# A change to a kernel

A Trainium2 kernel in raw Bass. Each change is traced through the code before it is run; then its result is given, and at the end why.

## The inputs

From the reference program:

~~~python
D_MODEL = 1024
BATCH = 1
SEQ = 512
DEPTH = 2
GRID_W = 64
CTX_LEN = 256
N_EVEN = (DEPTH + 1) // 2
N_ODD = DEPTH // 2
EPS = 1e-6
ML_HEADS = 4
ML_DK = 64
ML_DV = 128
ML_CHUNK = 64
SC_WIDTH = D_MODEL // 2
CONV_K = 3
HYB_SIZES = (ML_HEADS * ML_DK, ML_HEADS * ML_DK, ML_HEADS * ML_DV, ML_HEADS * ML_DV, 4 * ML_HEADS, SC_WIDTH, SC_WIDTH, SC_WIDTH)
HYB_IN = sum(HYB_SIZES)
HYB_OUT = ML_HEADS * ML_DV + SC_WIDTH
ATT_HEADS = 16
KV_HEADS = 4
HEAD_DIM = 64
ATT_IN = (ATT_HEADS + 2 * KV_HEADS) * HEAD_DIM
Q_BLOCK = 128
ROPE_THETA = 10000.0
MLP_HIDDEN = 4 * D_MODEL
D_MIX = D_MODEL
D_POOL = D_MIX // 2
D_SGU = D_MIX // 2
POOL_WINDOWS = (2, 4, 8, 16)
N_POOL_GROUPS = len(POOL_WINDOWS)
POOL_GROUP_DIM = D_POOL // N_POOL_GROUPS
CHUNK = 128
SGU_HEADS = 4
SGU_HEAD_DIM = D_SGU // SGU_HEADS
D_IN = D_POOL + 2 * D_SGU
D_FF = 2816
CONV_WIDTH = 3
N_MOD = 6
DEEPNORM_ALPHA = (2.0 * DEPTH) ** 0.25
DEEPNORM_BETA = (8.0 * DEPTH) ** -0.25
LN_EPS = 1e-5
def setup_inputs(seed=0):
    out = dict(first_inputs(seed))
    for name, value in second_inputs(seed + 1).items():
        if name != "x":
            out[name + "_2"] = value
    return out
def setup_inputs(seed=0):
    import zlib
    import numpy as np
    out = dict(_drawn_inputs(seed))
    spreads = {}
    factors = {'mlstm_norm_g': 4.865, 'q_norm_g': 8.0, 'k_norm_g': 8.0}
    for name, (base, spread) in spreads.items():
        noise = np.random.default_rng([zlib.crc32(name.encode()), seed]).standard_normal(out[name].shape)
        drawn = base * np.exp(spread * noise) if base else spread * noise
        out[name] = __import__('jax').numpy.asarray(drawn.astype(out[name].dtype))
    for name, factor in factors.items():
        out[name] = (out[name] * factor).astype(out[name].dtype)
    return out
~~~

## The kernel

This version passes the check below. Parts that the changes do not touch are left out, as marked.

~~~python
from contextlib import ExitStack
import numpy as np
import concourse.bass as bass
from concourse import mybir
ALU = mybir.AluOpType
ACT = mybir.ActivationFunctionType
AX = mybir.AxisListType
F32 = mybir.dt.float32
F32R = mybir.dt.float32r
P = 128
D = 1024
KD = D // P
NC, NX = 256, 512
NT = NC + NX
TT = NT // P
MH, DK, DV = 4, 64, 128
SCW = 512
HID = 4096
AH, KVH, HD = 16, 4, 64
# ... lines 20 to 26 left out
GW = 36
PADW = NT + 4
N_HYB, N_OUT, N_MLP, N_ATT, N_MIX = 25, 8, 64, 12, 12
# ... lines 30 to 33 left out
T_ATT = T_MLP0 + N_MLP
T_AOUT = T_ATT + N_ATT
T_MLP1 = T_AOUT + N_OUT
T_S = T_MLP1 + N_MLP
# ... lines 38 to 52 left out
C_ID, C_ONE, C_BD, C_ROT, C_MF, C_MB, C_TRI, C_RC = [P * i for i in range(8)]
CON_N = 7 * P + 64
class At:
    def __init__(self, c, i=None, s=0):
        self.c, self.i, self.s = c, i, s
    def __add__(self, n):
        return At(self.c + n, self.i, self.s)
    def __mod__(self, n):
        assert self.i is None or self.s % n == 0
        return self.c % n
    def __floordiv__(self, n):
        assert self.i is None or self.s % n == 0
        return At(self.c // n, self.i, self.s // n)
    def times(self, n):
        return At(self.c * n, self.i, self.s * n)
    def value(self):
        return self.c if self.i is None else self.i * self.s + self.c
    def positive(self):
        assert self.i is None or self.c > 0, "a loop's first wait would be for nothing"
        return self.c > 0
def wait(eng, sem, at):
    if not isinstance(at, At):
        at = At(at)
    if at.positive():
        eng.wait_ge(sem, at.value())
def build(nc, xin, cvec, wstream, adaw, firstw, vecs_d, consts_d, rope_d, poolw_d, sguw_d, rows_d, out):
    ctx = ExitStack()
    with ctx:
        def sb(name, shape, dt=F32, where=ctx):
            return where.enter_context(nc.sbuf_tensor(name, shape, dt))
        def sem(name):
            return ctx.enter_context(nc.semaphore(name))
        X = sb("X", [P, KD, NT])
# ... lines 86 to 92 left out
        VEC = sb("VEC", [P, VEC_N])
        CON = sb("CON", [P, CON_N])
# ... lines 95 to 97 left out
        GAIN = sb("GAIN", [P, 2, 2, 2, KD])
        OFFS = sb("OFFS", [P, 2, KD])
        LNA = sb("LNA", [P, 4, KD])
        SQ = sb("SQ", [P, 2, NT])
        T = sb("T", [P, 2, PADW])
        RS = sb("RS", [P, NT])
        ACOL = sb("ACOL", [P, TT, GW])
        small = sb("small", [P, 56])
        RCOL = small[:, 32:56]
        ident = CON[:, C_ID:C_ID + P]
        ones = CON[:, C_ONE:C_ONE + P]
        blockones = CON[:, C_BD:C_BD + P]
        rotate = CON[:, C_ROT:C_ROT + P]
# ... lines 111 to 127 left out
        DN = sb("DN", [P, 2, TT], where=hyb)
# ... lines 129 to 136 left out
        p1.close()
        p2 = ExitStack()
        mixa = [sb("mixa_hi", [P, 4, NT], F32R, p2), sb("mixa_lo", [P, 4, NT], F32R, p2)]
        mixb = [sb("mixb_hi", [P, 4, NT], F32R, p2), sb("mixb_lo", [P, 4, NT], F32R, p2)]
        p2.close()
        hyb.close()
        MD, PD, KW, HT = X[:, 0, :], X[:, 1, :], (X[:, 2, :], X[:, 3, :]), [X[:, 4 + h, :] for h in range(MH)]
        p4 = ExitStack()
        h1 = [sb("h1_hi", [P, KD, NT], F32R, p4), sb("h1_lo", [P, KD, NT], F32R, p4)]
        hid0 = [sb("hid0_hi", [P, CH, NT], F32R, p4), sb("hid0_lo", [P, CH, NT], F32R, p4)]
        p4.close()
        att = ExitStack()
        AQ = sb("AQ", [P, 8, NX], where=att)
# ... lines 150 to 160 stand in the diff
        PR = sb("PR", [P, 4, NT], where=p6)
        PT = sb("PT", [P, 2, 2 * TT, 2, P], where=p6)
        RZ = sb("RZ", [P, NX], where=p6)
        AO = sb("AO", [P, NX], where=p6)
        NM = sb("NM", [P, 64], where=p6)
        ZS = sb("ZS", [P, 64], where=p6)
        ZR = sb("ZR", [P, 64], where=p6)
        p6.close()
        att.close()
        p7 = ExitStack()
        h3 = [sb("h3_hi", [P, KD, NX], F32R, p7), sb("h3_lo", [P, KD, NX], F32R, p7)]
        hid1 = [sb("hid1_hi", [P, CH, NX], F32R, p7), sb("hid1_lo", [P, CH, NX], F32R, p7)]
# ... lines 173 to 178 left out
        PA = sb("PA", [P, SGH, PAD + NX], where=p9)
        PS = sb("PS", [P, 2, PAD + NX], where=p9)
# ... lines 181 to 193 left out
        B4 = ctx.enter_context(nc.psum_tensor("B4", [P, 1024], F32))
        B6 = ctx.enter_context(nc.psum_tensor("B6", [P, 1024], F32))
        SB = (G[0], G[1], B4)
        def turned_at(n, part):
            return B6[:, 0:NX] if part == 0 else SB[(2 * n + 1) % 3][:, NX * (part - 1):NX * part]
        def ps(bank, a, b):
            return bank[:, NC + a:NC + b]
        first_in = [sem(f"first_in{i}") for i in range(N_FIRST // 3)]
        col_sigmoid, col_silu, first_done = map(sem, ("col_sigmoid", "col_silu", "first_done"))
        w_raw = [sem(f"w_raw{i}") for i in range(4)]
        ada_raw = [sem(f"ada_raw{i}") for i in range(2)]
        const_in, c2_in = map(sem, ("const_in", "c2_in"))
        x_in = [sem(f"x_in{i}") for i in range(2)]
        c_in, small_in, late_in, out_dma = map(sem, ("c_in", "small_in", "late_in", "out_dma"))
        w_hi, w_lo, tile_done = map(sem, ("w_hi", "w_lo", "tile_done"))
        tile_free = [sem(f"tile_free{i}") for i in range(2)]
        ada_used, silu_done, silu_ready = map(sem, ("ada_used", "silu_done", "silu_ready"))
        cb_free, mods, vlink = map(sem, ("cb_free", "mods", "vlink"))
        src_ready, hid_ready = map(sem, ("src_ready", "hid_ready"))
        sq_ready, acc_used, std_ready, rstd_ready, nt_ready, nhi_ready = map(
            sem, ("sq_ready", "acc_used", "std_ready", "rstd_ready", "nt_ready", "nhi_ready"))
        col_done, spread_done, var_ready, ln_f_ready = map(sem, ("col_done", "spread_done", "var_ready", "ln_f_ready"))
        gate_step, turned, turn_used = map(sem, ("gate_step", "turned", "turn_used"))
        x_back = [sem(f"x_back{i}") for i in range(2)]
        cu_done, acol_ps, acol_ready = map(sem, ("cu_done", "acol_ps", "acol_ready"))
        wb_args, wb_ready, bp_ready, qs_clear = map(sem, ("wb_args", "wb_ready", "bp_ready", "qs_clear"))
        k_turned, kw_ready, cloc_done, st_ready = map(sem, ("k_turned", "kw_ready", "cloc_done", "st_ready"))
        m_ps, md_ready, e_ready, d_ready, qs_ready = map(sem, ("m_ps", "md_ready", "e_ready", "d_ready", "qs_ready"))
        sc_done, sh_ready, p_ready, pv_done, den_ready, num_used = map(
            sem, ("sc_done", "sh_ready", "p_ready", "pv_done", "den_ready", "num_used"))
        hsq_ready, hsum_ready, hstd_ready, hrstd_ready, hscaled, ht_turned, so_ready, mix_ready = map(
# ... lines 225 to 232 stand in the diff
        az_ready, az_done, az_used, apv_used = map(sem, ("az_ready", "az_done", "az_used", "apv_used"))
        ln_hi_ready, ln_x_ready, ln_t_ready = map(sem, ("ln_hi_ready", "ln_x_ready", "ln_t_ready"))
        pooled, pool_done, v_turned, v_turn_used = map(sem, ("pooled", "pool_done", "v_turned", "v_turn_used"))
        v_var, v_std, v_normed, tri_ready, gated_ps, gated_ready, mix_hi, gate_hi = map(
            sem, ("v_var", "v_std", "v_normed", "tri_ready", "gated_ps", "gated_ready", "mix_hi", "gate_hi"))
        e_sq, e_acc, e_a_done, e_a_used, e_col, e_var, e_std, e_rstd, e_spread = map(
            sem, ("e_sq", "e_acc", "e_a_done", "e_a_used", "e_col", "e_var", "e_std", "e_rstd", "e_spread"))
        e_t, e_hi, e_src, x_up = map(sem, ("e_t", "e_hi", "e_src", "x_up"))
        ffconv0, ffconv, ffgelu, ffhi = map(sem, ("ffconv0", "ffconv", "ffgelu", "ffhi"))
        FULL, LAT = (0, NT), (NC, NT)
        def parts(rng):
            return [(0, NC), (NC, NT)] if rng == FULL else [(NC, NT)]
# ... lines 245 to 251 left out
        def freed(eng, t):
            wait(eng, tile_free[t % 2], t // 2 + 1)
# ... lines 254 to 260 left out
        def blk(i):
            return slice(P * i, P * (i + 1))
        def place(bank, k, parts_=slice(0, P)):
            at = 512 * (k // 3) + (DV + 1) * (k % 3)
            return bank[parts_, at:at + DV + 1]
# ... lines 266 to 272 left out
        def _(sp):
            sp.dma_start(VEC[:, :], vecs_d).then_inc(small_in, 16)
            for v in range(2):
                sp.dma_start(CB[:, v, :], cvec[v]).then_inc(c_in, 16)
            for n in range(0, N_FIRST, 3):
                sp.dma_start(FIRST[:, n:n + 3, :], firstw[:, n:n + 3, :]).then_inc(first_in[n // 3], 16)
                if n == 0:
                    sp.dma_start(X[:, 0:4, :], xin[:, 0:4, :]).then_inc(x_in[0], 16)
                if n == 3:
                    sp.dma_start(CON[:, :], consts_d).then_inc(const_in, 16)
                    sp.dma_start(X[:, 4:8, :], xin[:, 4:8, :]).then_inc(x_in[1], 16)
            def load(t):
                wait(sp, tile_done, t + -3)
                s = t % 4
                sp.dma_start(Wraw[:, s, :], wstream[bass.ds(t.value(), 1), :, :].rearrange("a p n -> p (a n)")
                             if t.i is not None else wstream[unit(t.c)]).then_inc(w_raw[s], 16)
            def stream(a, b):
                n = (b - a) // 4
                if n > 1:
                    with sp.Fori(0, n) as i:
                        for j in range(4):
                            load(At(a + j, i, 4))
                for u in range(a + (4 * n if n > 1 else 0), b):
                    load(At(u))
            for u in range(4):
                load(At(u))
            for u in range(4, N_HYB + 3):
                load(At(u))
            sp.wait_ge(pv_done, 2 * MH)
            sp.dma_start(X[:, 0:4, :], xin[:, 0:4, :]).then_inc(x_back[0], 16)
            for u in range(N_HYB + 3, T_HOUT + 6):
                load(At(u))
            sp.wait_ge(src_ready, 8 * S_MIX + 8)
            sp.dma_start(X[:, 4:8, :], xin[:, 4:8, :]).then_inc(x_back[1], 16)
# ... lines 307 to 313 stand in the diff
                sp.wait_ge(src_ready, 8 * s_set(l, 0) + 8)
                sp.dma_start(POW[:, :, :], poolw_d[l]).then_inc(late_in, 16)
                sp.dma_start(SW[:, :, :], sguw_d[l]).then_inc(late_in, 16)
                sp.dma_start(ROW[:, :, :], rows_d[l]).then_inc(late_in, 16)
                stream(t0 + 4, t0 + N_S)
            for p in range(2):
                for k in range(KD):
                    sp.wait_ge(ln_x_ready, KD * p + k + 1)
                    sp.dma_start(out[:, k, cols(p)], X[:, k, NC + 256 * p:NC + 256 * (p + 1)]).then_inc(out_dma, 16)
            sp.wait_ge(out_dma, 2 * 16 * KD)
        @block.gpsimd
        def _(pool):
            def load(n):
                wait(pool, ada_used, n + -(N_FIRST + 1))
                pool.dma_start(Araw[:, n % 2, :], adaw[bass.ds(n.value(), 1), :, :].rearrange("a p n -> p (a n)")
                               if n.i is not None else adaw[n.c]).then_inc(ada_raw[n % 2], 16)
            for n in range(2):
                load(At(N_FIRST + n))
            with pool.Fori(0, (2 * ADA - N_FIRST - 2) // 2) as i:
                for j in range(2):
                    load(At(N_FIRST + 2 + j, i, 2))
            pool.wait_ge(cb_free, 1)
            pool.dma_start(CB[:, 0, :], cvec[2]).then_inc(c2_in, 16)
            with pool.Fori(0, ADA) as i:
                for j in range(2):
                    load(At(2 * ADA + j, i, 2))
        @block.tensor
        def _(pe):
            def product(t, src, rng, kt=KD):
                wait(pe, w_lo, t + 1)
                wait(pe, tile_free[t % 2], t // 2)
                s = t % 4
                for a, b in parts(rng):
                    for k in range(kt):
                        hi, lo = src(k)
                        wh, wl = Whi[:, s, k * P:(k + 1) * P], Wlo[:, s, k * P:(k + 1) * P]
                        o = ps(G[t % 2], a, b)
# ... lines 351 to 354 left out
            def first_products(t, src, rng, sem, at, kt=KD, between=None, order=None):
                lag = 3 if rng == FULL else 4
                for n in range(kt + lag):
                    if between is not None:
                        between(n)
                    for e, nth in ((0, n), (1, n - lag)):
# ... lines 361 to 365 left out
                        if nth == 0:
                            wait(pe, w_lo, u + 1)
                            wait(pe, tile_free[u % 2], u // 2)
                        if e == 0:
                            pe.wait_ge(sem, (at + (nth + 1)).value())
                        hi, lo = src(k)
                        wh, wl = Whi[:, s, k * P:(k + 1) * P], Wlo[:, s, k * P:(k + 1) * P]
                        for a, b in parts(rng):
                            o = ps(G[u % 2], a, b)
# ... lines 375 to 438 left out
            def edge_end(e, t0, src, kt):
                for p in range(2):
                    for j in range(4):
                        t = At(t0 + j)
                        if p == 0:
                            wait(pe, w_lo, t + 1)
                            if j < 2:
                                wait(pe, tile_free[t % 2], t // 2)
                            else:
                                pe.wait_ge(e_a_used, 4 * e + j - 1)
                        elif j >= 2:
                            wait(pe, tile_free[t % 2], t // 2)
# ... lines 451 to 457 left out
            def edge_start(e, t0, src, sset):
                for p in range(2):
                    for k in range(KD):
                        for u in range(2):
                            t = At(t0 + u)
                            if k == 0:
# ... lines 464 to 466 left out
                                else:
                                    wait(pe, tile_free[t % 2], t // 2)
# ... lines 469 to 480 left out
            def turn(n, first, count):
                freed(pe, At(5 + n if n < 4 else T_ATT + n - 4))
                wait(pe, turn_used, n)
# ... lines 484 to 521 left out
            def gate_columns():
# ... lines 523 to 527 left out
                for d in range(2):
                    for h in range(MH):
                        sel = ident[0:GW, 32 * d + h:32 * d + h + 1].to_broadcast([GW, P])
                        at = 2 * TT * GW + TT * (MH * d + h)
# ... lines 532 to 544 left out
            def chunk_states(j, d):
                pe.wait_ge(kw_ready, 2 * j + 2)
                pe.wait_ge(turn_used, 2 * j + 2)
# ... lines 548 to 572 left out
            def scores(h):
                kb = DK * (h % 2)
                if h == 0:
                    pe.wait_ge(turn_used, 4)
                else:
                    pe.wait_ge(num_used, 2 * h)
                for i in range(TT):
                    last = pe.matmul(B6[:, NC + P * i:NC + P * (i + 1)], HK[kb:kb + DK, h // 2, blk(i)],
                                     HQ[kb:kb + DK, h // 2, blk(i)], start=True, stop=True)
                last.then_inc(sc_done, 1)
            def numerators(q):
# ... lines 584 to 589 left out
                for i in range(TT):
                    k = WALK[d].index(i)
                    last = pe.matmul(place(B6, i), PD[:, blk(i)], HV[:, i, h, :], start=True, stop=(k == 0))
                    if k > 0:
                        last = pe.matmul(place(B6, i), QS[:, h % 2, blk(i)], ST[:, d, k - 1, :], start=False, stop=True)
                last.then_inc(pv_done, 1)
            def turn_head(h):
                pe.wait_ge(hscaled, h + 1)
                wait(pe, mix_ready, h)
                for i in range(TT):
                    last = pe.transpose(B4[:, NC + P * i:NC + P * (i + 1)], HT[h][:, blk(i)], ident)
                last.then_inc(ht_turned, 1)
            for t in range(2, N_HYB):
                product(At(t), src, FULL)
# ... lines 604 to 624 left out
                if k < 3 or k == 7:
                    return mixa[0][:, min(k, 3), :], mixa[1][:, min(k, 3), :]
                return mixb[0][:, k - 3, :], mixb[1][:, k - 3, :]
            def last_head(n):
                if n == 2:
                    turn_head(MH - 1)
            first_products(At(T_HOUT), mixed, FULL, src_ready, At(8 * S_MIX), between=last_head, order=HOUT_K)
            for m in range(2, KD):
                product(At(T_HOUT + m), mixed, FULL)
            norm_stats(1, FULL)
            mlp(T_MLP0, h1, hid0, FULL, S_N1, H_M0)
            norm_stats(2, FULL)
            src = tiles(h2)
# ... lines 638 to 646 stand in the diff
                for qt in range(4):
                    col = 8 * (n - 2) + 2 * qt
# ... lines 649 to 665 stand in the diff
                    first_products(At(T_ATT), src, FULL, src_ready, At(8 * S_N2))
                elif t > 1:
# ... lines 668 to 683 stand in the diff
                if n == 0:
                    pe.wait_ge(tile_free[0], (T_AOUT + 1) // 2)
                    pe.wait_ge(tile_free[1], T_AOUT // 2)
                if n == 1:
                    pe.wait_ge(qk_std, 3)
                wait(pe, aexp_done, 2 * n - 1)
                wait(pe, at_used_act, 2 * n - 2)
                wait(pe, at_used_dve, n - 1)
                for a, b in ((0, 512), (512, NT)):
                    for e in range(2):
                        kb = HD * e
                        last = pe.matmul(SB[(2 * n + e) % 3][:, a:b], AQ[kb:kb + HD, j, qt * P:(qt + 1) * P],
                                         AK[kb:kb + HD, j // 4, a:b], start=True, stop=True)
                        if b == NT:
                            last.then_inc(as_done, 1)
            def turn_probs(n, part):
                pe.wait_ge(aexp_done, 2 * n + (1 if part == 0 else 2))
                if part == 0:
                    if n == 0:
                        pe.wait_ge(qk_ready, 10)
# ... lines 704 to 706 left out
                for u in range(4):
                    e, i = divmod(4 * part + u, TT)
                    last = pe.transpose(o[:, u * P:(u + 1) * P], PR[:, (2 * n + e) % 4, i * P:(i + 1) * P], ident)
                last.then_inc(at_done, 1)
            def spread_sums(j):
                pe.wait_ge(az_ready, j + 1)
                pe.wait_ge(at_used_act, 2 * min(4 * j + 4, 2 * AH - 1) + 1)
                for qt in range(4):
                    for e in range(2):
                        col = 8 * j + 2 * qt + e
                        last = pe.matmul(B6[HD * e:HD * (e + 1), qt * P:(qt + 1) * P],
                                         ZR[:, col:col + 1].to_broadcast([P, HD]), ident, start=True, stop=True)
                last.then_inc(az_done, 1)
            def attend(r, i):
# ... lines 721 to 726 left out
                for e in range(2):
                    g = 2 * (j // 4) + e
                    last = pe.matmul(B6[HD * e:HD * (e + 1), 512 + 2 * P * half:512 + 2 * P * (half + 1)],
                                     AV[:, i, g * HD:(g + 1) * HD], PT[:, r % 2, TT * e + i, :, :],
# ... lines 731 to 755 left out
            for l in range(2):
                t0 = T_S + l * N_S
                src = latent(hs)
                def pool_product(g):
                    pe.wait_ge(pooled, 4 * l + g + 1)
                    if g == 0:
                        pe.wait_ge(late_in, 16 + 48 * (l + 1))
# ... lines 763 to 819 left out
        def _(act):
# ... lines 821 to 827 left out
            def square(n, k, rng):
# ... lines 829 to 831 left out
                dst = RS if k == 0 else SQ[:, k % 2, :]
                act.activation(dst[:, a:b], X[:, k, a:b], ACT.Square).then_inc(sq_ready, 1)
# ... lines 834 to 838 left out
            def norm(n, rng, par, which):
                deviation(n, rng)
                dst = (h0, h1, h2, h3)[n]
# ... lines 842 to 849 left out
            def mlp(t0, hid, rng, h0_, after, edge=None):
                a0, b0 = rng
                off = 0 if rng == FULL else NC
                def chunk(i, c0, last=False):
                    for j in range(CH):
# ... lines 855 to 858 left out
                        act.activation(T[:, j % 2, a0:b0], g, ACT.Relu).then_inc(tile_free[t % 2], 1)
# ... lines 860 to 878 left out
            def edge_square(e, p, k):
# ... lines 880 to 884 left out
                dst = RS[:, c] if k == 0 else SQ[:, k % 2, c]
                act.activation(dst, X[:, k, NC + c.start:NC + c.stop], ACT.Square).then_inc(e_sq, 1)
# ... lines 887 to 938 left out
            def ln_upper(e):
                l, which = divmod(e - 1, 2)
                def upper(p, k):
                    act.wait_ge(e_t, 16 * e + 8 * p + k + 1)
                    scale, bias = GAIN[:, l, 1, which, k:k + 1], OFFS[:, which, k:k + 1]
                    x = X[:, k, NC + 256 * p:NC + 256 * (p + 1)]
                    act.activation(hs[0][:, k, cols(p)], x, ACT.Identity, scale=scale, bias=bias).then_inc(e_hi, 1)
# ... lines 946 to 950 left out
                    act.activation(SQ[:, k % 2, cols(p)], x, ACT.Identity, scale=scale, bias=bias).then_inc(e_hi, 1)
# ... lines 952 to 964 left out
            for v in range(2):
                act.activation(SQ[:, v, 0:NT], CB[:, v, 0:NT], ACT.Sigmoid).then_inc(silu_done, 1)
# ... lines 967 to 978 left out
            def columns():
# ... lines 980 to 984 left out
                act.activation(STAB[:, :, :], B4[:, TT * GW:2 * TT * GW].rearrange("p (i g) -> p i g", g=GW), ACT.Exp,
                               scale=-1.0).then_inc(acol_ready, 1)
            def keep_scores(h):
# ... lines 988 to 990 left out
                act.activation(SH[:, :], ps(B6, 0, NT), ACT.Copy, scale=DK ** -0.5).then_inc(sh_ready, 1)
# ... lines 992 to 1009 left out
            def forward_part(q):
                act.wait_ge(den_ready, q + 1)
                for i in range(TT):
                    last = act.activation(HT[q // 2][:, blk(i)], place(B6, i)[:, 0:DV], ACT.Copy,
                                          scale=DN[:, 0, i:i + 1])
                last.then_inc(num_used, 1)
            def head_square(h):
                act.wait_ge(num_used, 2 * h + 2)
                wait(act, hsum_ready, h)
                act.activation(RS[:, :], HT[h], ACT.Square).then_inc(hsq_ready, 1)
# ... lines 1020 to 1023 left out
            for t in range(N_HYB):
                evac(At(t))
                g = ps(G[t % 2], a, b)
                if t == 0:
# ... lines 1028 to 1030 left out
                    act.activation(rows[1][0:GW, :], g[64:64 + GW, :], ACT.Identity,
                                   bias=VEC[64:64 + GW, gb:gb + 1]).then_inc(tile_free[0], 1)
                    act.wait_ge(tile_free[0], 1)
                    act.activation(rows[2][0:GW, :], rows[1][0:GW, :], ACT.Abs).then_inc(gate_step, 1)
                    act.wait_ge(gate_step, 2)
                    act.activation(rows[2][0:GW, :], rows[2][0:GW, :], ACT.Exp, scale=-1.0).then_inc(gate_step, 1)
                    act.wait_ge(gate_step, 3)
                    act.activation(rows[2][0:GW, :], rows[2][0:GW, :], ACT.Ln, bias=1.0).then_inc(gate_step, 1)
                elif t < 3:
                    act.activation(HQ[:, t - 1, :], g, ACT.Copy).then_inc(tile_free[t % 2], 1)
                elif t < 5:
                    act.activation(HK[:, t - 3, :], g, ACT.Copy).then_inc(tile_free[t % 2], 1)
                elif t < 9:
                    n = t - 5
                    wait(act, turned, n - 1)
                    act.activation(T[:, n % 2, 0:NT], g, ACT.Copy).then_inc(tile_free[t % 2], 1)
                elif t < 17 and t % 2 == 1:
                    n = (t - 9) // 2
                    wait(act, cu_done, n - 1)
                    act.activation(SQ[:, n % 2, 0:NT], g, ACT.Copy).then_inc(tile_free[1], 1)
                elif t >= 21:
# ... lines 1052 to 1054 left out
                    act.activation(SQ[:, h % 2, 0:NT], g, ACT.Sigmoid).then_inc(tile_free[t % 2], 1)
# ... lines 1056 to 1077 left out
            for m in range(KD):
                split_hi(At(T_HOUT + m + 2))
                if m:
                    freed(act, At(T_HOUT + m - 1))
                    square(1, m - 1, FULL)
            freed(act, At(T_HOUT + KD - 1))
            square(1, KD - 1, FULL)
            norm(1, FULL, 0, 1)
            def last_chunk(k):
                square(2, k, FULL)
# ... lines 1088 to 1092 left out
            mlp(T_MLP0, hid0, FULL, H_M0, last_chunk)
            act.wait_ge(mods, 3)
            norm(2, FULL, 1, 0)
            for t in range(N_ATT):
                evac(At(T_ATT + t))
                g = G[(T_ATT + t) % 2]
                if t < 2:
                    n = 4 + t
                    wait(act, turned, n - 1)
                    act.activation(T[:, n % 2, 0:NT], ps(g, 0, NT), ACT.Copy).then_inc(
                        tile_free[(T_ATT + t) % 2], 1)
                else:
                    n = t - 2
                    a, b = FULL if t < 4 else LAT
                    if n < 2:
                        act.wait_ge(turned, 6)
                    elif n < 4:
                        wait(act, qk_n, n - 1)
                    else:
                        wait(act, qk_ready, n - 1)
                    if n < 2:
                        act.activation(T[:, n % 2, a:b], ps(g, a, b), ACT.Copy).then_inc(
                            tile_free[(T_ATT + t) % 2], 1)
                        freed(act, At(T_ATT + t))
                        wait(act, qk_stat, n - 1)
                        act.activation(SQ[:, n % 2, a:b], T[:, n % 2, a:b], ACT.Square).then_inc(qk_sq, 1)
                    else:
                        wait(act, qk_stat, n - 1)
                        act.activation(SQ[:, n % 2, a:b], ps(g, a, b), ACT.Square).then_inc(qk_sq, 1)
                        act.wait_ge(qg_ready, 1)
# ... lines 1123 to 1132 stand in the diff
                           bias=VEC[:, VEC_AT["eps"]:VEC_AT["eps"] + 1]).then_inc(qk_std, 1)
            def weigh(e):
                act.wait_ge(amax_ready, e + 1)
                if e >= 4:
                    n = (e - 4) // 2
                    act.wait_ge(at_done, 3 * n + 2 + e % 2)
                act.activation(PR[:, e % 4, :], SB[e % 3][:, 0:NT], ACT.Exp, bias=NM[:, e:e + 1],
                               scale=QR[:, e:e + 1], accum_out=ZS[:, e:e + 1]).then_inc(aexp_done, 1)
            def keep_sums(j):
                act.wait_ge(az_done, j + 1)
                wait(act, apv_used, j)
                act.activation(RZ[:, :], B6[:, 0:NX], ACT.Copy).then_inc(az_used, 1)
            def attended_upper(j):
# ... lines 1146 to 1167 left out
            def enter(k):
                if k == 0:
                    act.wait_ge(mods, 4)
                act.activation(T[:, k % 2, 0:NX], X[:, k, NC:NT], ACT.Identity, scale=GAIN[:, 0, 0, 0, k:k + 1],
                               bias=MOD[:, 0, 0, k:k + 1]).then_inc(ln_f_ready, 1)
                act.activation(hs[0][:, k, :], X[:, k, NC:NT], ACT.Identity, scale=GAIN[:, 0, 0, 0, k:k + 1],
                               bias=MOD[:, 0, 0, k:k + 1]).then_inc(ln_hi_ready, 1)
            mlp(T_MLP1, hid1, LAT, H_M1, enter, edge=0)
            for l in range(2):
                t0 = T_S + l * N_S
                def pooled_upper(g):
                    act.wait_ge(pool_done, 4 * l + g + 1)
                    pscale = VEC_AT["pool_scale"] + 4 * l + g
                    act.activation(ms[0][:, g, :], B6[:, 512 * (g % 2):512 * (g % 2) + NX], ACT.Copy,
                                   scale=VEC[:, pscale:pscale + 1]).then_inc(mix_hi, 1)
# ... lines 1183 to 1185 left out
                for t in range(N_MIX):
                    evac(At(t0 + t))
                    g = half(G[(t0 + t) % 2]) if l == 1 and t < 2 else ps(G[(t0 + t) % 2], NC, NT)
                    free = tile_free[(t0 + t) % 2]
# ... lines 1190 to 1197 left out
                    if t == 5:
                        act.wait_ge(v_var, l + 1)
                        act.activation(small[:, 24:28], small[:, 16:24].rearrange("p (c s) -> p c s", s=2)[:, :, 1],
                                       ACT.Sqrt, bias=VEC[:, VEC_AT["ln_eps"]:VEC_AT["ln_eps"] + 1]).then_inc(v_std, 1)
# ... lines 1202 to 1211 left out
                for c0, n_up in ((0, CH), (1, CH), (2, NF - 2 * CH)):
                    for j in range(n_up):
# ... lines 1214 to 1217 left out
                        act.activation(GP[:, j % 2, 2:2 + NX], g, ACT.Copy).then_inc(tile_free[t % 2], 1)
# ... lines 1219 to 1224 left out
                        act.activation(hid2[0][:, j, :], SQ[:, j % 2, 0:NX], ACT.Copy).then_inc(ffhi, 1)
# ... lines 1226 to 1231 left out
        def _(dve):
            links = [0]
            def link(ins):
                links[0] += 1
                ins.then_inc(vlink, 1)
                dve.wait_ge(vlink, links[0])
# ... lines 1238 to 1254 left out
            def vec(name, n=0, w=1):
                return VEC[:, VEC_AT[name] + n:VEC_AT[name] + n + w]
# ... lines 1257 to 1266 left out
            def add_squares(n, k, rng, total=False):
# ... lines 1268 to 1274 left out
                dve.tensor_tensor(RS[:, a:b], RS[:, a:b], SQ[:, k % 2, a:b], ALU.add).then_inc(acc_used, 1)
            def norm(n, rng, par, which):
                off = 0 if n < 3 else NC
                dst = (h0, h1, h2, h3)[n]
                c0, c1 = rng[0] // P, rng[1] // P
                dve.wait_ge(std_ready, n + 1)
                dve.reciprocal(RCOL[:, c0:c1], RCOL[:, c0:c1]).then_inc(rstd_ready, 1)
# ... lines 1282 to 1303 left out
            def add_residual(t, m, rng, par, gate):
# ... lines 1305 to 1310 left out
                last.then_inc(tile_free[t % 2], 1)
# ... lines 1312 to 1351 left out
            def edge(e, t0, gate, middle, shift, lower, more=True):
                l = max(e - 1, 0) // 2
                def add(p, k):
# ... lines 1355 to 1364 left out
                    dve.tensor_tensor(RS[:, c], RS[:, c], SQ[:, k % 2, c], ALU.add).then_inc(e_acc, 1)
# ... lines 1366 to 1376 left out
                def moments(p):
# ... lines 1378 to 1390 left out
                    else:
                        dve.reciprocal(rc(0), rc(0)).then_inc(e_rstd, 1)
                for m in range(4):
# ... lines 1394 to 1397 left out
                    dve.scalar_tensor_tensor(out=X[:, m, NC:NT], in0=ps(G[t % 2], NC, NT), scalar=gate(m),
                                             in1=X[:, m, NC:NT], op0=ALU.mult, op1=ALU.add).then_inc(tile_free[t % 2], 1)
# ... lines 1400 to 1477 left out
            for v in range(2):
                dve.wait_ge(silu_done, 2 * v + 2)
                dve.tensor_tensor(CB[:, v, 0:NT], CB[:, v, 0:NT], SQ[:, v, 0:NT], ALU.mult).then_inc(silu_ready, 1)
# ... lines 1481 to 1617 left out
            for t in range(N_HYB):
# ... lines 1619 to 1632 left out
                if 6 <= t < 10:
                    n = t - 6
                    dve.wait_ge(turned, n + 1)
                    dve.tensor_copy(HV[:, :, n, 0:DV],
                                    B6[:, 0:NT].rearrange("p (i c) -> p i c", c=P)).then_inc(turn_used, 1)
# ... lines 1638 to 1642 left out
                if 9 <= t < 17 and t % 2 == 0:
# ... lines 1644 to 1649 left out
                    dve.tensor_tensor(T[:, 0, 1:1 + NC], SQ[:, j % 2, 0:NC], ps(g, 0, NC), ALU.mult)
                    link(dve.tensor_tensor(T[:, 0, 3 + NC:3 + NT], SQ[:, j % 2, NC:NT], ps(g, NC, NT), ALU.mult))
                    dve.sem_inc(tile_free[t % 2], 1)
                    dve.sem_inc(cu_done, 1)
                    y = CY[:, j, 1:771]
                    link(dve.tensor_scalar(y, T[:, 0, 0:770], vec("conv_w", j), None, ALU.mult))
                    for k in (1, 2):
                        link(dve.scalar_tensor_tensor(out=y, in0=T[:, 0, k:k + 770], scalar=vec("conv_w", 4 * k + j),
                                                      in1=y, op0=ALU.mult, op1=ALU.add))
                if 17 <= t < 21:
                    j = t - 17
                    dve.wait_ge(tile_done, t + 1)
                    dve.tensor_tensor(CY[:, j, 1:1 + NC], CY[:, j, 1:1 + NC], ps(g, 0, NC), ALU.mult)
                    link(dve.tensor_tensor(CY[:, j, 3 + NC:3 + NT], CY[:, j, 3 + NC:3 + NT], ps(g, NC, NT), ALU.mult))
                    dve.sem_inc(tile_free[t % 2], 1)
# ... lines 1665 to 1694 left out
            for m in range(KD):
                if m % 4 == 0:
                    dve.wait_ge(x_back[m // 4], 16)
                add_residual(At(T_HOUT + m), m, FULL, 0, 2)
                if m:
                    add_squares(1, m - 1, FULL)
            add_squares(1, KD - 1, FULL)
            norm(1, FULL, 0, 1)
            def next_mods(m):
                if m == 5:
                    dve.wait_ge(ada_used, 2 * ADA - N_FIRST)
                    dve.sem_inc(cb_free, 1)
                    add_bias(1, 1, 2, 0, ADA)
                    gains(1, 1, 0, 2)
                    gains(1, 1, 1, 2)
                    dve.sem_inc(mods, 1)
            mlp(T_MLP0, hid0, FULL, H_M0, 0, 1, 1, 2, next_mods, lambda k: add_squares(2, k, FULL))
            dve.wait_ge(silu_done, 6)
            dve.tensor_tensor(CB[:, 0, 0:NT], CB[:, 0, 0:NT], T[:, 0, 0:NT], ALU.mult).then_inc(silu_ready, 1)
# ... lines 1714 to 1737 stand in the diff
                if 1 <= t < 3:
                    n = 4 + t - 1
# ... lines 1740 to 1758 stand in the diff
                link(dve.tensor_reduce(NM[:, e:e + 1], SB[e % 3][:, 0:NT], AX.X, ALU.max, negate=True))
                dve.tensor_tensor(NM[:, e:e + 1], NM[:, e:e + 1], QR[:, e:e + 1], ALU.mult).then_inc(amax_ready, 1)
            def invert_sums(j):
                dve.wait_ge(aexp_done, 8 * j + 8)
                dve.reciprocal(ZR[:, 8 * j:8 * j + 8], ZS[:, 8 * j:8 * j + 8]).then_inc(az_ready, 1)
            def attended(j):
                dve.wait_ge(apv_done, 2 * j + 2)
                dve.wait_ge(az_used, j + 1)
                wait(dve, src_ready, 8 * S_AO + j)
                wait(dve, ao_hi_ready, j)
                dve.tensor_tensor(AO[:, :], B6[:, NX:2 * NX], RZ[:, :], ALU.mult).then_inc(apv_used, 1)
            def attended_lower(j):
                dve.wait_ge(ao_hi_ready, j + 1)
                dve.tensor_tensor(ao[1][:, j, :], AO[:, :], ao[0][:, j, :].bitcast(F32),
# ... lines 1773 to 1778 stand in the diff
                    top(2 * n + 3)
                if n % 2 == 0:
                    wait(dve, apv_done, n // 2 - 1)
                dve.wait_ge(at_done, 3 * n + 3)
                dve.tensor_copy(PT[:, n // 2 % 2, 8:12, n % 2, :],
                                turned_at(n, 2).rearrange("p (i t) -> p i t", t=P)).then_inc(at_used_dve, 1)
                if n % 4 == 3:
                    invert_sums(n // 4)
                if n % 4 == 1 and n > 4:
                    attended(n // 4 - 1)
                if n % 4 == 2 and n > 4:
                    attended_lower(n // 4 - 1)
# ... lines 1791 to 1797 left out
            def fold_norm(n, lng, lnb, ln, nxt, which):
                if nxt is not None:
                    scale1, shift = GAIN[:, nxt, 0, which, :], MOD[:, nxt, 0, 24 * which:24 * which + 8]
                    link(dve.tensor_tensor(GAIN[:, n // 2, 1, n % 2, :], scale1, vec(lng, 8 * ln, 8), ALU.mult))
                    link(dve.tensor_tensor(OFFS[:, n % 2, :], scale1, vec(lnb, 8 * ln, 8), ALU.mult))
                    link(dve.tensor_tensor(OFFS[:, n % 2, :], OFFS[:, n % 2, :], shift, ALU.add))
                f = ALPHA if nxt is not None else 1.0
                link(dve.tensor_scalar(LNA[:, 0, :], vec(lng, 8 * ln, 8), f, None, ALU.mult))
                link(dve.tensor_scalar(LNA[:, 1, :], vec(lnb, 8 * ln, 8), f, None, ALU.mult))
            def enter(k):
# ... lines 1808 to 1811 left out
                dve.tensor_scalar(X[:, k, NC:NT], X[:, k, NC:NT], ALPHA, None, ALU.mult)
# ... lines 1813 to 1822 left out
            for l in range(2):
                t0 = T_S + l * N_S
                def pool_tokens(g, w):
                    freed(dve, At(t0 + 4 + g))
                    src_ = PA[:, g, :]
                    for e in range(g + 1):
                        link(dve.tensor_tensor(PS[:, e % 2, PAD:], src_[:, PAD:], src_[:, PAD - 2 ** e:PAD + NX - 2 ** e],
                                               ALU.add))
                        src_ = PS[:, e % 2, :]
# ... lines 1832 to 1834 left out
                    link(dve.scalar_tensor_tensor(out=po, in0=src_[:, PAD:], scalar=1.0 / w, in1=PA[:, g, PAD:],
                                                  op0=ALU.mult, op1=ALU.subtract))
                    link(dve.tensor_tensor(small[:, 0:16], src_[:, PAD:PAD + 16], CON[:, C_RC + 16 * g:C_RC + 16 * (g + 1)],
                                           ALU.mult))
                    dve.tensor_tensor(po[:, 0:16], small[:, 0:16], PA[:, g, PAD:PAD + 16], ALU.subtract).then_inc(pooled, 1)
                def pooled_lower(g):
                    dve.wait_ge(mix_hi, 4 * l + g + 1)
                    dve.scalar_tensor_tensor(out=ms[1][:, g, :], in0=B6[:, 512 * (g % 2):512 * (g % 2) + NX],
                                             scalar=vec("pool_scale", 4 * l + g), in1=ms[0][:, g, :].bitcast(F32),
# ... lines 1844 to 1860 left out
                for t in range(N_MIX):
                    split_lo(At(t0 + t + 2))
                    if t == 0:
# ... lines 1864 to 1866 left out
                        dve.wait_ge(late_in, 16 + 48 * (l + 1))
# ... lines 1868 to 1870 left out
                    if 1 <= t < 5:
                        n = 4 * l + t - 1
                        dve.wait_ge(v_turned, n + 1)
                        dve.tensor_copy(VT[:, :, (t - 1) * P:t * P],
                                        B6[:, 0:NX].rearrange("p (i c) -> p i c", c=P)).then_inc(v_turn_used, 1)
# ... lines 1876 to 1929 left out
                for c0, n_up in ((0, CH), (1, CH), (2, NF - 2 * CH)):
                    for j in range(n_up):
# ... lines 1932 to 1957 left out
                        dve.tensor_tensor(SQ[:, j % 2, 0:NX], T[:, j % 2, 0:NX],
                                          half(g) if c0 == 0 and j == 0 else ps(g, NC, NT),
                                          ALU.mult).then_inc(tile_free[(t + 1) % 2], 1)
# ... lines 1961 to 1964 left out
                    if c0 < 2:
                        for m in range(KD):
# ... lines 1967 to 1971 left out
                            dve.scalar_tensor_tensor(out=X[:, m, NC:NT], in0=ps(G[t % 2], NC, NT),
                                                     scalar=MOD[:, l, 0, 40 + m:41 + m], in1=X[:, m, NC:NT],
                                                     op0=ALU.mult, op1=ALU.add).then_inc(tile_free[t % 2], 1)
# ... lines 1975 to 1987 left out
def pack(x):
# ... lines 1989 to 2003 left out
    at = np.cumsum([0, 256, 256, 512, 512, 16, 512, 512, 512])
# ... lines 2005 to 2090 left out
~~~

## The check

Each version is built for the chip and then run in the instruction-level simulator with its race detector on. The run must end, and the outputs must be finite and agree with the reference within bounds. A version can fail by a data race, a semaphore race, a deadlock, NaN or inf, wrong values, a read of memory that it has not written, or a refusal by the build. The simulator fills memory that was never written with NaN and refuses most reads of bytes that still belong to an earlier tile.

## Change 1, to the kernel above

~~~diff
--- before.py
+++ after.py
@@ -150,11 +150,13 @@
         AK = sb("AK", [P, 2, NT], where=att)
         AV = sb("AV", [P, TT, KVH * HD], where=att)
         QR = sb("QR", [P, 64], where=att)
+        KR = sb("KR", [P, 2, 2 * TT], where=att)
         p5 = ExitStack()
         h2 = [sb("h2_hi", [P, KD, NT], F32R, p5), sb("h2_lo", [P, KD, NT], F32R, p5)]
         ROPE = sb("ROPE", [P, 2, NX], where=p5)
         QN = sb("QN", [P, 2, NT], where=p5)
         RT = sb("RT", [P, NX], where=p5)
+        SWAP = sb("SWAP", [P, 2, NX], where=p5)
         p5.close()
         p6 = ExitStack()
         ao = [sb("ao_hi", [P, KD, NX], F32R, p6), sb("ao_lo", [P, KD, NX], F32R, p6)]
@@ -225,8 +227,9 @@
             sem, ("hsq_ready", "hsum_ready", "hstd_ready", "hrstd_ready", "hscaled", "ht_turned", "so_ready", "mix_ready"))
         chi_ready, hhi_ready = map(sem, ("chi_ready", "hhi_ready"))
         hsq2_ready, hidhi_ready = map(sem, ("hsq2_ready", "hidhi_ready"))
-        qk_sq, qk_stat, qk_std, qk_n, rot_done, qk_ready, qr_ready, qg_ready = map(
-            sem, ("qk_sq", "qk_stat", "qk_std", "qk_n", "rot_done", "qk_ready", "qr_ready", "qg_ready"))
+        qk_sq, qk_stat, qk_std, qk_n, swapped, qk_ready, qr_ready, qg_ready, kr_ready, k_spread_done = map(
+            sem, ("qk_sq", "qk_stat", "qk_std", "qk_n", "swapped", "qk_ready", "qr_ready", "qg_ready", "kr_ready",
+                  "k_spread_done"))
         as_done, amax_ready, aexp_done, at_done, at_used_act, at_used_dve, apv_done, ao_hi_ready = map(
             sem, ("as_done", "amax_ready", "aexp_done", "at_done", "at_used_act", "at_used_dve", "apv_done",
                   "ao_hi_ready"))
@@ -307,7 +310,20 @@
             stream(T_HOUT + 6, T_ATT + 4)
             sp.wait_ge(src_ready, 8 * S_N2 + 1)
             sp.dma_start(ROPE[:, :, :], rope_d).then_inc(late_in, 16)
-            stream(T_ATT + 4, T_S)
+            def swap_halves(n):
+                if n < 2:
+                    sp.wait_ge(qk_n, n + 1)
+                else:
+                    sp.wait_ge(tile_free[(T_ATT + 2 + n) % 2], (T_ATT + 2 + n) // 2 + 1)
+                wait(sp, qk_ready, n - 1)
+                x_ = (QN if n < 2 else T)[:, n % 2, NC:NT]
+                for g in range(0, P, 16):
+                    sp.dma_start(SWAP[g:g + 16, n % 2, :], x_[g ^ 16:(g ^ 16) + 16, :]).then_inc(swapped, 16)
+            for t in range(4, N_ATT + 3):
+                load(At(T_ATT + t))
+                for n in {7: (0,), 8: (1, 2), 9: (3, 4)}.get(t, (t - 5,) if t > 9 else ()):
+                    swap_halves(n)
+            stream(T_ATT + N_ATT + 3, T_S)
             for l in range(2):
                 t0 = T_S + l * N_S
                 stream(t0, t0 + 4)
@@ -638,9 +654,21 @@
             def k_stats(n):
                 pe.wait_ge(qk_sq, n + 1)
                 wait(pe, qk_std, n)
-                for a, b in parts(FULL):
-                    last = pe.matmul(ps(B4, a, b), blockones, SQ[:, n % 2, a:b], start=True, stop=True)
+                for i in range(TT):
+                    at = 64 + 2 * TT * n + 2 * i
+                    last = pe.matmul(B4[:, at:at + 2], SQ[:, n % 2, blk(i)], blockones[:, 0:P:HD], start=True, stop=True)
                 last.then_inc(qk_stat, 1)
+            def k_spread(n):
+                pe.wait_ge(kr_ready, n + 1)
+                if n == 0:
+                    pe.wait_ge(turn_used, 6)
+                wait(pe, qk_n, n)
+                for i in range(TT):
+                    for e in range(2):
+                        last = pe.matmul(ps(B6, i * P, (i + 1) * P)[HD * e:HD * (e + 1), :],
+                                         KR[:, n, 2 * i + e:2 * i + e + 1].to_broadcast([P, HD]), ident, start=True,
+                                         stop=True)
+                last.then_inc(k_spread_done, 1)
             def q_stats(n):
                 pe.wait_ge(qk_sq, n + 1)
                 pe.wait_ge(qk_std, 2)
@@ -649,17 +677,6 @@
                     last = pe.matmul(B4[:, col:col + 2], SQ[:, n % 2, NC + qt * P:NC + (qt + 1) * P],
                                      blockones[:, 0:P:HD], start=True, stop=True)
                 last.then_inc(qk_stat, 1)
-            def qk_rotate(n):
-                if n < 2:
-                    pe.wait_ge(qk_n, n + 1)
-                else:
-                    freed(pe, At(T_ATT + 2 + n))
-                wait(pe, qk_ready, n - 1)
-                if n == 0:
-                    pe.wait_ge(turn_used, 6)
-                src_ = QN if n < 2 else T
-                pe.matmul(B6[:, NX * (n % 2):NX * (n % 2 + 1)], rotate, src_[:, n % 2, NC:NT], start=True,
-                          stop=True).then_inc(rot_done, 1)
             for t in range(N_ATT):
                 rng = FULL if t < 4 else LAT
                 if t == 0:
@@ -668,16 +685,13 @@
                     product(At(T_ATT + t), src, rng)
                 if 1 <= t < 3:
                     turn(4 + t - 1, 0, TT)
+                if 4 <= t < 6:
+                    k_spread(t - 4)
                 if 3 <= t < 5:
                     k_stats(t - 3)
                 if t >= 5:
                     q_stats(t - 3)
-                if 4 <= t < 6:
-                    qk_rotate(t - 4)
-                if t >= 5:
-                    qk_rotate(t - 3)
             q_stats(9)
-            qk_rotate(9)
             def scores_of(n):
                 j, qt = n // 4, n % 4
                 pe.wait_ge(qk_ready, j + 3)
@@ -1123,10 +1137,9 @@
                         act.activation(T[:, n % 2, a:b], ps(g, a, b), ACT.Copy, scale=small[:, 0:1]).then_inc(
                             tile_free[(T_ATT + t) % 2], 1)
                     if 1 <= n < 3:
-                        a, b = FULL
                         act.wait_ge(qk_stat, n)
-                        wait(act, qk_n, n - 1)
-                        act.activation(RS[:, a:b], ps(B4, a, b), ACT.Sqrt, scale=1.0 / HD,
+                        at = 64 + 2 * TT * (n - 1)
+                        act.activation(KR[:, n - 1, :], B4[:, at:at + 2 * TT], ACT.Sqrt, scale=1.0 / HD,
                                        bias=VEC[:, VEC_AT["eps"]:VEC_AT["eps"] + 1]).then_inc(qk_std, 1)
             act.wait_ge(qk_stat, 10)
             act.activation(QR[:, :], B4[:, 0:64], ACT.Sqrt, scale=1.0 / HD,
@@ -1714,24 +1727,31 @@
             dve.tensor_tensor(CB[:, 0, NT:D], CB[:, 0, NT:D], T[:, 1, 0:D - NT], ALU.mult).then_inc(silu_ready, 1)
             dve.wait_ge(silu_ready, 6)
             norm(2, FULL, 1, 0)
+            def k_invert(n):
+                dve.wait_ge(qk_std, n + 1)
+                dve.reciprocal(KR[:, n, :], KR[:, n, :]).then_inc(kr_ready, 1)
             def k_finish(n):
-                dve.wait_ge(qk_std, n + 1)
-                link(dve.reciprocal(RS[:, :], RS[:, :]))
-                dve.scalar_tensor_tensor(out=QN[:, n, :], in0=T[:, n, 0:NT], scalar=vec("k_g"), in1=RS[:, :],
-                                         op0=ALU.mult, op1=ALU.mult).then_inc(qk_n, 1)
-                dve.wait_ge(qk_n, n + 1)
-                dve.tensor_copy(AK[:, n, 0:NC], QN[:, n, 0:NC])
+                dve.wait_ge(k_spread_done, n + 1)
+                for dst, a, b in ((AK[:, n, 0:NC], 0, NC), (QN[:, n, NC:NT], NC, NT)):
+                    last = dve.scalar_tensor_tensor(out=dst, in0=T[:, n, a:b], scalar=vec("k_g"), in1=ps(B6, a, b),
+                                                    op0=ALU.mult, op1=ALU.mult)
+                last.then_inc(qk_n, 1)
             def qk_turn(n):
                 wait(dve, qk_ready, n)
                 if n < 2:
                     dst, x_ = AK[:, n, NC:NT], QN[:, n, NC:NT]
+                    dve.wait_ge(qk_n, n + 1)
                 else:
                     dst, x_ = AQ[:, n - 2, :], T[:, n % 2, NC:NT]
                     freed(dve, At(T_ATT + 2 + n))
                 link(dve.tensor_tensor(RT[:, :], x_, ROPE[:, 0, :], ALU.mult))
-                dve.wait_ge(rot_done, n + 1)
-                link(dve.tensor_tensor(dst, B6[:, NX * (n % 2):NX * (n % 2 + 1)], ROPE[:, 1, :], ALU.mult))
+                dve.wait_ge(swapped, 128 * (n + 1))
+                link(dve.tensor_tensor(dst, SWAP[:, n % 2, :], ROPE[:, 1, :], ALU.mult))
                 dve.tensor_tensor(dst, dst, RT[:, :], ALU.add).then_inc(qk_ready, 1)
+            def signed_sine():
+                dve.wait_ge(late_in, 16)
+                link(dve.tensor_reduce(small[:, 1:2], rotate, AX.X, ALU.add, negate=True))
+                link(dve.tensor_scalar(ROPE[:, 1, :], ROPE[:, 1, :], small[:, 1:2], None, ALU.mult))
             dve.tensor_scalar(small[:, 0:1], vec("q_g"), HD ** -0.5, None, ALU.mult).then_inc(qg_ready, 1)
             for t in range(N_ATT):
                 split_lo(At(T_ATT + t + 2))
@@ -1740,19 +1760,19 @@
                     dve.wait_ge(turned, n + 1)
                     dve.tensor_copy(AV[:, :, (n - 4) * P:(n - 3) * P],
                                     B6[:, 0:NT].rearrange("p (i c) -> p i c", c=P)).then_inc(turn_used, 1)
-                if t == 4:
-                    dve.wait_ge(late_in, 16)
+                if t == 2:
+                    signed_sine()
+                if 4 <= t < 6:
+                    k_finish(t - 4)
                 if 3 <= t < 5:
-                    if t == 4:
-                        qk_turn(0)
-                    k_finish(t - 3)
-                if t == 5:
-                    qk_turn(1)
-                if t >= 5:
-                    qk_turn(t - 3)
+                    k_invert(t - 3)
+                if t in (5, 6):
+                    qk_turn(t - 5)
+                if t >= 6:
+                    qk_turn(t - 4)
+            qk_turn(8)
             dve.wait_ge(qk_std, 3)
             dve.reciprocal(QR[:, :], QR[:, :]).then_inc(qr_ready, 1)
-            qk_turn(9)
             dve.wait_ge(qr_ready, 1)
             def top(e):
                 dve.wait_ge(as_done, e + 1)
@@ -1773,6 +1793,7 @@
                                   ALU.subtract).then_inc(src_ready, 1)
             top(0)
             top(1)
+            qk_turn(9)
             for n in range(2 * AH):
                 if n + 1 < 2 * AH:
                     top(2 * n + 2)
~~~

### Trace

1. Hunks in order.
   - Buffers: `KR` [P,2,12] (96 B) in `att`; `SWAP` [P,2,512] (4096 B) at the end of `p5`.
   - Semaphores: `rot_done` goes; `swapped`, `kr_ready`, `k_spread_done` arrive.
   - SP: `swap_halves(n)`, eight 16-partition DMAs into `SWAP[:, n % 2]`, interleaved with loads T_ATT+4 to T_ATT+14.
   - PE: `k_stats` writes columns of B4; new `k_spread` writes B6; `qk_rotate` removed.
   - ACT: Sqrt now goes from B4 into `KR`.
   - DVE: `k_invert`, new `k_finish`, `qk_turn` reading `SWAP`, `signed_sine`, later turns, and `qk_turn(9)` after `top(0)`, `top(1)`.

2. Space. With `att` the p5 stage is AQ 16384, AK 6144, AV 6144, QR 256, KR 96, h2 49152, ROPE 4096, QN 6144, RT 2048, SWAP 4096 = 94560 B. The p6 stage, with ao 32768, PR 12288, PT 24576, RZ and AO 4096 and 768 of small ones, is 103520 B, already the larger. So the peak grows by at most 96 B there. The grand total cannot be formed, and the growth is small.

3. Overlays. Does the delayed `qk_turn(9)` read bytes that p6 already overwrites? Relative to `att`'s start, ROPE is 78176 to 82272, RT 88416 to 90464, SWAP 90464 to 94560; PT is 74080 to 98656 and covers all three. PR ends at 74080 and NM starts at 102752. Thus `weigh` and `top` do not touch them. PT is filled after `at_done`, and the first `turn_probs` has `pe.wait_ge(qk_ready, 10)`. That closes it.

4. `k_stats`. Addresses are `64 + 12n + 2i`: 64 to 75 for n=0, 76 to 87 for n=1, all in B4's first bank. ACT reads the same bank. `wait(pe, qk_std, n)` holds k_stats(1) behind the first Sqrt, and `pe.wait_ge(qk_std, 2)` holds q_stats behind the second. Each matmul is `start=True, stop=True`, so clearing bits over the bank (the Trainium skill, PSUM) leaves finished data in place. Sound.

5. `k_spread`. The broadcast stationary column times `ident` gives out[m, c] = KR[c], on 64 partitions per half, at B6 256 to 1023 in 128-column pieces; the piece edge at 512 keeps each in one bank. `turn_used` 6 protects the first write, `wait(pe, qk_n, n)` the second. `k_finish` takes one PSUM input and one SBUF input, and waits `k_spread_done`. `KR` is written by ACT before `qk_std`, inverted before `kr_ready`. Legal and ordered.

6. `signed_sine`. Output m of the old matmul used rotate[m^16, m]; the negated row sum is -rotate[m, m^16]. These agree if `rotate` is antisymmetric with one entry per row; its construction is left out. `late_in` 16 covers ROPE, and the reduce is linked before its use. Nothing printed speaks against it.

7. Could the engines lock? DVE at t=4 needs k_spread(0), which needs kr_ready 1 from DVE t=3, which needs qk_std 1 from ACT t=3, which needs k_stats(0) at PE t=3. ACT t=4 needs qk_n 1, supplied by DVE t=4. SP loads T_ATT+7, then swap 0 waits qk_n 1. DVE t=7 splits T_ATT+9, loaded after swap 2, which needs qk_ready 1 from DVE t=5. A late trip: DVE t=11 splits T_ATT+13, loaded after swap 7, which needs qk_ready 6 from t=9. Swap 9 needs qk_ready 8 from t=11. `top(0)` and `top(1)` need scores_of(0), which wants qk_ready 3 and all attention tiles freed, the last of them by ACT after qk_ready 8. No cycle appears.

8. Buffer reuse of SWAP and T. Swap n+2 rewrites a SWAP slot after `wait(sp, qk_ready, n - 1)`, here n+1, so the turn that read it is done. ACT rewrites the T slot after the same count. Both are sound only if the turn's own wait truly shows that its swap landed.

9. Does it? Every swap DMA has `.then_inc(swapped, 16)`, eight per n, on one semaphore, and the reader has `dve.wait_ge(swapped, 128 * (n + 1))`. Can swap n+1 be in flight while turn n waits? For n=0: on DVE at t=5 the order is `k_finish(1)`, raising qk_n to 2, then `qk_turn(0)`, waiting for 128. On SP, swap 0 is issued after qk_n 1; then load T_ATT+8, held only by tile_done T_ATT+5; then swap 1, whose conditions are qk_n 2 and `wait(sp, qk_ready, 0)`, which `positive()` turns into nothing.

10. Does tile_done T_ATT+5 imply swap 0 finished? It comes from product T_ATT+4, which needs w_lo and the freeing of tile T_ATT+2 by ACT. Neither depends on `swapped`, and no SP wait on it exists. So all sixteen DMAs of swaps 0 and 1 may be outstanding together, with 256 increments possible while the wait asks for 128.

11. Does SP's issue order help? The Trainium skill's DMA page says completion is not FIFO per issuing engine, and that when DMAs in flight share a semaphore a wait can pass on the later one's increments; it asks for one semaphore per in-flight slot. To the check, count 128 could be met by seven DMAs of swap 0 plus one of swap 1; on the chip, early engine completions of swap 1 could fill the count while rows of SWAP[:, 0] are still stale or never written. A finding.

12. It recurs. Swap 2 needs qk_ready 1, the end of turn 0, while turn 1 still waits for 256; in a middle trip swap 6 needs qk_ready 5, while turn 5 waits for 768. At the last, swap 9 needs qk_ready 8 and turn 8 waits for 1152. Only turn 9, waiting for 1280, sees the total.

13. Weighing. Space, overlays, PSUM use and progress closed. The remaining fault is that the wait for 128 on `swapped` can be met by different sets of DMA increments, as nothing orders swap 1's increments after it. The read of SWAP behind it is unordered as a consequence, but the ambiguous wait is the root and is met first. The forecast is a semaphore race at `qk_turn(0)`, with a data race on SWAP as the alternative label.

Verdict before the run: it fails with a semaphore race (chance of passing: 6 in 100).

### Result

The version failed with a semaphore race.

~~~text
SemaphoreRace: DVE (I-16276) waits for semaphore $187 swapped >= 128, which can be met by SP (I-186) (incremented it to 16), SP (I-187) (incremented it to 32), SP (I-188) (incremented it to 48), SP (I-189) (incremented it to 64), SP (I-190) (incremented it to 80), SP (I-191) (incremented it to 96), SP (I-192) (incremented it to 112), SP (I-193) (incremented it to 128) and also by SP (I-188) (incremented it to 48), SP (I-189) (incremented it to 64), SP (I-190) (incremented it to 80), SP (I-191) (incremented it to 96), SP (I-192) (incremented it to 112), SP (I-193) (incremented it to 128), SP (I-197) (incremented it to 144), SP (I-198) (incremented it to 160): on hardware the wait may pass after either.
~~~

## Trying a fix

Steps 9 to 11 found it: the wait for 128 on `swapped` is met by I-186 to I-193 (swap 0), or by I-188 to I-193 with I-197 and I-198, two DMAs of swap 1. Each `SWAP` slot needs its own semaphore, keeping both swaps in flight.

~~~diff
--- before.py
+++ after.py
@@ -228,7 +228,8 @@
         chi_ready, hhi_ready = map(sem, ("chi_ready", "hhi_ready"))
         hsq2_ready, hidhi_ready = map(sem, ("hsq2_ready", "hidhi_ready"))
-        qk_sq, qk_stat, qk_std, qk_n, swapped, qk_ready, qr_ready, qg_ready, kr_ready, k_spread_done = map(
-            sem, ("qk_sq", "qk_stat", "qk_std", "qk_n", "swapped", "qk_ready", "qr_ready", "qg_ready", "kr_ready",
+        qk_sq, qk_stat, qk_std, qk_n, qk_ready, qr_ready, qg_ready, kr_ready, k_spread_done = map(
+            sem, ("qk_sq", "qk_stat", "qk_std", "qk_n", "qk_ready", "qr_ready", "qg_ready", "kr_ready",
                   "k_spread_done"))
+        swapped = [sem(f"swapped{i}") for i in range(2)]
         as_done, amax_ready, aexp_done, at_done, at_used_act, at_used_dve, apv_done, ao_hi_ready = map(
             sem, ("as_done", "amax_ready", "aexp_done", "at_done", "at_used_act", "at_used_dve", "apv_done",
@@ -319,5 +320,5 @@
                 x_ = (QN if n < 2 else T)[:, n % 2, NC:NT]
                 for g in range(0, P, 16):
-                    sp.dma_start(SWAP[g:g + 16, n % 2, :], x_[g ^ 16:(g ^ 16) + 16, :]).then_inc(swapped, 16)
+                    sp.dma_start(SWAP[g:g + 16, n % 2, :], x_[g ^ 16:(g ^ 16) + 16, :]).then_inc(swapped[n % 2], 16)
             for t in range(4, N_ATT + 3):
                 load(At(T_ATT + t))
@@ -1746,5 +1747,5 @@
                     freed(dve, At(T_ATT + 2 + n))
                 link(dve.tensor_tensor(RT[:, :], x_, ROPE[:, 0, :], ALU.mult))
-                dve.wait_ge(swapped, 128 * (n + 1))
+                dve.wait_ge(swapped[n % 2], 128 * (n // 2 + 1))
                 link(dve.tensor_tensor(dst, SWAP[:, n % 2, :], ROPE[:, 1, :], ALU.mult))
                 dve.tensor_tensor(dst, dst, RT[:, :], ALU.add).then_inc(qk_ready, 1)
~~~

Turn n waits for 128 * (n // 2 + 1), the total of all swaps of its parity up to n. Swap n+2 is issued only after `qk_ready` n+1, hence after turn n's wait, so no uncounted increment can meet it. Each semaphore ends at 640 after five swaps. One more semaphore is used, and no wait is added that could close a cycle. What remains is a fault hidden behind the first, likely in the sign column or its left-out constants. Chance of passing: 88 in 100.

The patched version passed the check.

The pass confirms that one semaphore per `SWAP` slot removes the ambiguous wait, and no second fault showed in the simulator; the patched version was not run on a chip. The patch cures the fault and gives up nothing: swaps of the two slots may still overlap, and no wait is added. One `qk_turn` serves all ten turns, so the later repeats are mended by the same lines. The doubt about the sign column did not come true.

## Why change 1 failed

The rule is the one in the Trainium skill's DMA page: completion is not FIFO per issuing engine, and each in-flight slot wants its own semaphore. The page reports stale reads on trn2 from such sharing, so a chip can be harmed: `SWAP` rows may be read before their DMA lands. Before the change, `rot_done` counted one PE matmul per turn, and matmuls complete in program order.

The trace in hindsight. Steps 9 to 11 decided it and hold: the shared count, no SP wait on `swapped` between swaps 0 and 1, and completion that is not FIFO. Step 11's seven DMAs plus one is a valid variant of the six plus two in the message. Step 12's later repeats follow from the code, though no run reported them. Step 6 rested on the left-out contents of `rotate`, and step 10 on product and evacuation lines partly left out; the message bears out that the swaps may overlap. The patched version leaves the new space, B6, sign and progress code unchanged, so its pass bears out steps 2 to 8 on them in the simulator.

To carry over. When several DMAs feed alternating buffer slots through one semaphore, check whether the next slot's DMAs are ordered after the reader's wait, or after all the increments which that wait counts. If they are ordered after neither, a cumulative count does not show which slot landed.
